# A change to a kernel

A Trainium2 kernel in raw Bass. Each change is traced through the code before it is run; then its result is given, and at the end why.

## The inputs

From the reference program:

~~~python
D_MODEL = 1024
BATCH = 1
SEQ = 256
DEPTH = 2
N_MIXERS = 2
N_RET = (DEPTH + 1) // 2
N_LRU = DEPTH // 2
RET_HEADS = D_MODEL // 256
RET_DK = 256
RET_DV = 2 * RET_DK
RET_QK_W = RET_HEADS * RET_DK
RET_V_W = RET_HEADS * RET_DV
RET_CHUNK = 128
ROPE_BASE = 10000.0
LRU_WIDTH = 1536
LRU_BLOCK = 256
LRU_BLOCKS = LRU_WIDTH // LRU_BLOCK
LRU_CONV = 4
LRU_C = 8.0
D_FF = ((8 * D_MODEL // 3 + 255) // 256) * 256
NORM_EPS = 1e-6
DEPTH_2 = 1
GRID_W = 64
CTX_LEN = 256
D_SSD = D_MODEL
SSD_HEADDIM = 64
SSD_HEADS = D_SSD // SSD_HEADDIM
SSD_GROUPS = 4
SSD_HEADS_PER_GROUP = SSD_HEADS // SSD_GROUPS
SSD_STATE = 128
CONV_W = 5
CHUNK = 128
CONV_DIM = D_SSD + 2 * SSD_GROUPS * SSD_STATE
D_FOURIER = D_MODEL // 2
FOURIER_GROUPS = 4
FOURIER_CH = D_FOURIER // FOURIER_GROUPS
D_MIX = D_SSD + D_FOURIER
D_PROJ = D_SSD + CONV_DIM + 2 * SSD_HEADS + D_FOURIER
N_EXPERT_GROUPS = 4
EXPERTS_PER_GROUP = 8
N_EXPERTS = N_EXPERT_GROUPS * EXPERTS_PER_GROUP
TOP_K_INNER = 2
def setup_inputs(seed=0):
    out = dict(first_inputs(seed))
    for name, value in second_inputs(seed + 1).items():
        if name != "x":
            out[name + "_2"] = value
    return out
def setup_inputs(seed=0):
    import zlib
    import numpy as np
    out = dict(_drawn_inputs(seed))
    spreads = {}
    factors = {'lru_gate_b': 14.461,
     'ctx_2': 4.232,
     'norm1_2': 2.885,
     'conv_b_2': 8.0,
     'd_skip_2': 200.0,
     'ssd_norm_2': 3.546,
     'b_rg_2': 21.957,
     'b_re_2': 18.345,
     'norm2_2': 3.251}
    for name, (base, spread) in spreads.items():
        noise = np.random.default_rng([zlib.crc32(name.encode()), seed]).standard_normal(out[name].shape)
        drawn = base * np.exp(spread * noise) if base else spread * noise
        out[name] = jnp.asarray(drawn.astype(out[name].dtype))
    for name, factor in factors.items():
        out[name] = (out[name] * factor).astype(out[name].dtype)
    return out
~~~

## The kernel

This version passes the check below. Parts that the changes do not touch are left out, as marked.

~~~python
from contextlib import ExitStack
import numpy as np
import concourse.bass as bass
from concourse import mybir
F32 = mybir.dt.float32
F32R = mybir.dt.float32r
I32 = mybir.dt.int32
ALU = mybir.AluOpType
ACT = mybir.ActivationFunctionType
AX_X = mybir.AxisListType.X
P = 128
T = 256
D = 1024
KD = D // P
# ... lines 15 to 35 left out
BPC = 8
# ... lines 37 to 39 left out
ROT = 6
# ... lines 41 to 134 left out
    yield "row", 0
    yield "row", 1
    yield "states", 0
    yield "row", 2
    yield "row", 3
    for pair in range(SH // 2):
        if pair % 2 and pair + 1 < SH // 2:
            yield "cb", (pair + 1) // 2
        if pair + 2 < SH // 2:
            yield "row", 2 * pair + 4
            yield "row", 2 * pair + 5
        yield "y", pair
for _kind, _i in head_order():
    if _kind == "states":
        _tiles("state", SG_)
    else:
        _seq.append((_kind, _i))
_tiles("mix_out", 4)
_tiles("route", 1)
_tiles("t_tok", 4)
_seq.append(("route", 1))
for _n, _item in enumerate(_seq):
    TILE[_item] = _n
GATHER0 = [TILE["route", 1] % ROT, ROT - TILE["route", 1] % ROT]
assert GATHER0 in ([2, 4], [4, 2])
def two_blocks(nc, a, out):
    ctx = ExitStack()
    with ctx:
        def sb(name, shape, dt=F32):
            x = ctx.enter_context(nc.sbuf_tensor(name, shape, dt))
            base[name] = nc.sbuf_base - 4 * int(np.prod(shape[1:]))
            return x
        def over(of, off, name, *dims):
            return nc.alloc_sbuf_tensor_at(name, [P, *dims], F32R, offset=base[of] + 4 * off)
        def sem(name):
            return ctx.enter_context(nc.semaphore(name))
        ps = ctx.enter_context(nc.psum_tensor("ps", [P, 8, 512], F32))
        base = {}
        ring = [sb(f"ring{s}", [P, UNIT]) for s in range(RING)]
        X = sb("X", [P, KD, T])
        ones = sb("ones", [P, P])
        ident = sb("ident", [P, P])
        upper = sb("upper", [P, P])
        iota = sb("iota", [P, CAP])
        vec = sb("vec", [P, NVEC])
        cst = sb("cst", [P, 2560])
        lr2 = sb("lr2", [P, 2, T])
        mod = sb("mod", [P, 6 * KD, 2])
        coef = sb("coef", [P, 3, KD])
        csil = sb("csil", [P, KD, STRIP])
        act2 = sb("act2", [P, 2, 512])
        small = sb("small", [P, 640])
        rounds = sb("rounds", [P, 1], I32)
        a_lat = sb("a_lat", [ND, T])
        wdt = sb("wdt", [P, KD, ND])
        HM = sb("HM", [P, 2 * KD, T])
        SQ = sb("SQ", [P, KD, T])
        work = sb("work", [P, 13888])
        H, M = HM[:, 0:KD, :], HM[:, KD:2 * KD, :]
        flat_hm = HM[:, :, :].rearrange("p a b -> p (a b)")
        flat_sq = SQ[:, :, :].rearrange("p a b -> p (a b)")
        flat_cst = cst[:, :]
        lnb, rstd = lr2[:, 0, :], lr2[:, 1, :]
        def cut(v, *dims):
            if len(dims) == 1:
                return v
            if len(dims) == 2:
                return v.rearrange("p (a b) -> p a b", b=dims[1])
            return v.rearrange("p (a b c) -> p a b c", b=dims[1], c=dims[2])
        def at(off, *dims, of=None):
            return cut((work if of is None else of)[:, off:off + int(np.prod(dims))], *dims)
        def col(name, i=0, n=1, rows=P):
            return vec[0:rows, VOFF[name][0] + i:VOFF[name][0] + i + n]
        q, k, v, sg = at(0, HEADS * 2, T), at(2048, HEADS * 2, T), at(4096, 2, HEADS * DV), at(8192, KV, T)
        rope_tmp = at(12288, 2, 512)
        sT = at(3072, 2, 384, of=flat_hm)
        on = at(0, 4, 512, of=flat_sq)
        ost = at(0, 8, 6, of=small)
        omv = at(48, 8, 2, of=small)
        rtok = small[:, 80:82]
        osd, ors = small[:, 64:72], small[:, 72:80]
        rcos, rsin = cst[:, 0:512], cst[:, 512:1024]
        decay = at(1024, HEADS, 384, of=flat_cst)
        in_hi, in_lo = over("HM", KD * T, "in_hi", KD, T), over("SQ", 0, "in_lo", KD, T)
        hid_hi, hid_lo = over("work", 0, "hid_hi", KF, T), over("work", KF * T, "hid_lo", KF, T)
        w_at = [("ring5", 0), ("ring5", 2 * CHUNK), ("HM", 0)]
        w_hi = [over(of, off, f"w_hi{n}", CHUNK) for n, (of, off) in enumerate(w_at)]
        w_lo = [over(of, off + CHUNK, f"w_lo{n}", CHUNK) for n, (of, off) in enumerate(w_at)]
        sg_hi, sg_lo = over("work", 0, "sg_hi", KV, T), over("work", 8192, "sg_lo", KV, T)
        MIX0 = CHUNK_AT["mix_out"][0]
        def set_of(n):
            return (n - MIX0) % SPLIT if n >= MIX0 else n % SPLIT
        def part_hi(n):
            return w_hi[set_of(n)]
        def part_lo(n):
            return w_lo[set_of(n)]
        def set_free(n):
            return MIX0 if MIX0 <= n < MIX0 + SPLIT else n - SPLIT + 1
        sq2, scaled_up = at(6180, KD, T), at(13312, 2, T)
        upad, uc, gy, li = at(0, KL, LPAD + T), at(3108, KL, T), at(6180, KL, T), at(9256, KL, T)
        la = at(0, KL, T)
        lr_tail = at(12328, KL - KD, T)
        sp4, nsp4 = small[:, 96:96 + KL], small[:, 108:108 + KL]
        lsp = at(120, 3, KL, of=small)
        half_bias = small[:, 504:504 + 2 * KL]
        go_hi, go_lo = over("work", 0, "go_hi", KL, T), over("work", 9256, "go_lo", KL, T)
        def r_tiles(i, n=1):
# ... lines 242 to 247 stand in the diff
        def xs_both(m):
            lo, hi = m % 4 * T, 1536 + m * T
            return at(lo, 2, hi - lo)[:, :, 0:T]
        xs_tok, b_tok = at(5632, 4, D), at(9728, 2, KB * P)
        mix = at(10752, KX + FG, T)
        h0 = at(0, SG_, 512, of=flat_sq)
        dtx, dtc = act2[0:ND, :, 0:T], lr2[0:ND, :, :]
        dta, dtb, scr = (x[0:ND] for x in (at(1024, 2, T), at(10752, 2, T), at(2048, 2, T, of=flat_cst)))
        wfour = act2[:, :, T:2 * T]
        spec = at(2048, 2, T, of=flat_cst)
        elog, sneg, stot = small[0:ND, 161:162], small[0:ND, 160:161], small[0:ND, 162:163]
        tok6 = at(256, 6, ND, of=small)
        a_lo, a_hi = (x[0:ND] for x in (over("lr2", 0, "a_lo", T), over("lr2", T, "a_hi", T)))
        one_of = over("csil", 4 * (NG + NE), "pick", ND)[0:ND]
        xw = cut(ring[SLOT[DENSE - 1]][:, :], 4, D)
        decm = at(0, 4, 768, of=flat_hm)
        ce_at = [at(3072 + 512 * i, 512, of=flat_hm) for i in range(2)] + [at(512 * i, 512, of=flat_cst) for i in range(2)]
        xf, xb = xs_tok[:, 0:2, :], xs_tok[:, 2:4, :]
        cbx = at(0, 2, 2, 384)
        ysq = [at(9728, 512), at(10240, 512), at(2048, 512, of=flat_cst), at(0, 512, of=flat_sq)]
        ccs = cst[:, 0:256]
        clx, slx = at(256, 2, T, of=flat_cst), at(768, 2, T, of=flat_cst)
        smask = at(1280, 2, 384, of=flat_cst)
        zz = at(0, 2, 512)
        four = f"ring{FOUR_SLOT}"
        four_hi, four_lo = over(four, 0, "four_hi", FG, T), over(four, FG * T, "four_lo", FG, T)
        y_hi, y_lo = over("work", 5632, "y_hi", KX, T), over("work", 7680, "y_lo", KX, T)
        rstd_tok, dev_tok = small[:, 452:454], small[:, 454:456]
        shift_bias = small[:, 456:456 + NG + NE]
        csil_flat = csil[:, :, :].rearrange("p a b -> p (a b)")
        wdt_flat = wdt[:, :, :].rearrange("p a b -> p (a b)")
        wr = [cut(x[:, 0:4 * (NG + NE)], 4, NG + NE) for x in (csil_flat, wdt_flat)]
        t_hi, t_lo = over("HM", KD * T, "t_hi", 2, D), over("work", 11600, "t_lo", 2, D)
        logits = at(288, 2, NG + NE)
        posP, gateP = at(7360, NE // 4 + 1, 8), at(7432, NE // 4 + 1, 8)
        msk, gw, pos1 = at(512, 2, NE), at(576, 2, NE), at(640, 2, NE)
        rt = at(704, 24, 64)
        S2, SGb, SGt = over("work", 2240, "S2", 2, 2, T), at(3264, 2, 2, T), over("work", 4288, "SGt", 2, T)
        xg = at(7504, 2, KD, T)
        gs, hs, hT = at(4800, FE), at(5312, FE), at(6848, KE, P)
        yp_hi, yp_lo = over("work", 5824, "yp_hi", D), over("HM", 0, "yp_lo", D)
        gcol = at(448, 2, 1, of=small)
        slot_full = [sem(f"slot_full{i}") for i in range(RING)]
        x_in = [sem(f"x_in{j}") for j in range(4)]
        first_in = [sem(f"first_in{j}") for j in range(4)]
        slot_used = [sem(f"slot_used{i}") for i in range(RING)]
        bank_full = [sem(f"bank_full{i}") for i in range(ROT)]
        bank_read = [sem(f"bank_read{i}") for i in range(ROT)]
        s = {n: sem(n) for n in (
            "ld_vec", "rtok_full", "rtok_ready", "g_ready", "gate_hi", "gate_lo",  "ld_glob", "ld_ret", "ld_ssd", "ld_ctx", "ld_wdt", "ld_wfour", "ld_route", "four_hi_ready", "y_hi_ready", "y_lo_ready", "dev_ready", "rtk_ready", "bias_ready",
            "ones_set", "csil_zero", "csil_ready", "w_hi_ready", "w_lo_ready", "chunk_used", "in_hi_ready", "in_lo_ready",
            "sq_ready", "osq_ready", "osum_ready", "sum_ready", "silu_ready", "hid_ready", "gy_ready", "pool_ready", "pool_step", "stats_full", "rstd_ready", "scaled_ready", "h_ready", "x_ready", "rope_done",
            "on_ready", "omv_ready", "osd_ready", "pads_zero", "uc_ready", "tap_ready", "lsp_dve", "lsp_act", "a_ready",
            "th_ready", "lsq_arg", "lsq_ready", "g_done", "go_hi_ready", "go_ready", "mod_full", "wt_ready", "ctx_sum", "ctx_full", "ctx_dev", "ctx_rstd", "ctx_v", "ctx_w", "ctx_hi_ready", "ctx_lo_ready", "coef_ready", "wdt_hi_ready", "wdt_lo_ready", "center_ready", "x_mod",
            "dt_dve", "dt_act", "dt_ready", "xw_ready", "xd_ready", "rl_ready", "cl_ready", "ce_ready", "dec_ready",
            "m_ready", "y_ready", "exp_arg", "exp_ready", "msk_ready", "count_full", "route_ready", "moe_init",
            "eq_ready", "sel_ready", "gath_full", "xg_ready", "sc_full", "sc_free", "gu_full", "gs_ready",
            "hs_ready", "ht_full", "ht_ready", "y_full", "yp_ready", "ylo_ready", "thi_ready", "gcol_ready", "out_done", "held_in", "dve_step", "act_step", "a_hi_ready", "a_split", "gain_ready", "last_dve")}
        def bank(t):
            return ps[:, t % ROT, :]
        def down_bank(col, cols):
            return (4, 5, 0, 1)[col // cols]
        def await_room(pe, t):
            if t >= ROT:
                pe.wait_ge(bank_read[t % ROT], t // ROT)
        def await_full(eng, t):
            eng.wait_ge(bank_full[t % ROT], t // ROT + 1)
        def await_read(eng, t):
            eng.wait_ge(bank_read[t % ROT], t // ROT + 1)
        def chunks_by(name, j):
            first, count = CHUNK_AT[name]
            if name == "ret_v":
                return first + 4 * (j + 1) + 2
            if name == "ret_out" or name.startswith("ffn_out"):
                return min(first + -(-2 * (j + 1) * (KV if name == "ret_out" else KF) // BPC) + 2, CHUNK_AT["mix_out"][0])
            if name in OUTER and j < 4:
                return first + 10 + j // 2
            upto = first + 2 * (j + 1) + 2
            return min(upto, first + count) if name == "lru_y" else upto
        def await_unit(eng, u):
# ... lines 328 to 408 left out
        def _(pool):
# ... lines 410 to 424 left out
            pool.dma_start(cst[:, :], a["ret_cst"]).then_inc(s["ld_ret"], 16)
# ... lines 426 to 446 left out
            for j in range(4):
                pool.wait_ge(s["ctx_hi_ready"], 2 * j + 2)
                pool.tensor_tensor(out=ctx_lo[:, 2 * j:2 * j + 2, :], in0=cx[:, 2 * j:2 * j + 2, :],
                                   in1=ctx_hi[:, 2 * j:2 * j + 2, :].bitcast(F32), op=ALU.subtract).then_inc(s["ctx_lo_ready"], 1)
# ... lines 451 to 455 left out
            pool.dma_start(cst[:, 0:2048], a["ssd_cst"]).then_inc(s["ld_ssd"], 16)
            pool.dma_start(wr[1], a["wroute"][:, 4:8, :]).then_inc(s["ld_route"], 16)
            await_full(pool, TILE["ssd_z", 3])
            for h in range(SH):
# ... lines 460 to 463 left out
                pool.tensor_tensor(out=cut(ce_at[h % 4], 2, T), in0=cut(act2[:, h % 2, :], 2, T), in1=cg, op=ALU.mult).then_inc(
                    s["ce_ready"], 1)
            for j in (1, 2):
                pool.wait_ge(s["sq_ready"], 4 * 6 + j + 1)
                settle(pool.tensor_tensor(out=SQ[:, 0:2, :], in0=SQ[:, 0:2, :], in1=SQ[:, 2 * j:2 * j + 2, :], op=ALU.add))
            pool.tensor_tensor(out=SQ[:, 0, :], in0=SQ[:, 0, :], in1=SQ[:, 1, :], op=ALU.add).then_inc(s["sum_ready"], 1)
        @block.tensor
        def _(pe):
# ... lines 472 to 478 left out
            def mm(o, l, r, start, stop, inc=None):
                i = pe.matmul(o, l, r, start=start, stop=stop)
                if left:
                    assert inc is None
                    i.then_inc(left.pop(), 1)
                elif inc is not None:
                    i.then_inc(inc, 1)
                return i
            def gemm(name, tile, mtiles, ktiles, src, ready=None, cols=T, per=2, first_block=0, first_tile=0):
                for m in range(mtiles):
# ... lines 489 to 491 left out
                    for c in range(ktiles):
# ... lines 493 to 498 left out
                        mm(bank(t)[:, (m % per) * cols:(m % per + 1) * cols], gemm.w[:, (b % BPU) * P:(b % BPU + 1) * P],
                           src(c), c == 0, c == ktiles - 1, bank_full[t % ROT] if last else None)
# ... lines 501 to 511 left out
            def split_gemm(name, mtiles, ktiles, hi, lo, ready=None, tile=None, first_m=0, unit=weights):
                for m in range(first_m, mtiles):
# ... lines 514 to 516 left out
                    for c in range(ktiles):
# ... lines 518 to 525 left out
                        wh, wl = (w[:, b % BPC * P:(b % BPC + 1) * P] for w in (part_hi(n), part_lo(n)))
                        o = bank(t)[:, (m % 2) * T:(m % 2 + 1) * T]
                        mm(o, wh, hi[:, c, :], c == 0, False)
                        mm(o, wh, lo[:, c, :], False, False)
                        mm(o, wl, hi[:, c, :], False, c == ktiles - 1,
                           bank_full[t % ROT] if c == ktiles - 1 and m % 2 == 1 else None)
            def outer_gemm(name, i, after):
                for c in range(KD):
# ... lines 534 to 538 left out
                    for m in range(BPC):
# ... lines 540 to 542 left out
                        wh, wl = (w[:, m * P:(m + 1) * P] for w in (part_hi(n), part_lo(n)))
                        o = bank(t)[:, (m % 2) * T:(m % 2 + 1) * T]
                        mm(o, wh, in_hi[:, c, :], c == 0 and m % 2 == 0, False)
                        mm(o, wh, in_lo[:, c, :], False, False)
                        mm(o, wl, in_hi[:, c, :], False, c == KD - 1 and m % 2 == 1,
                           bank_full[t % ROT] if c == KD - 1 and m % 2 == 1 else None)
                    after(c)
            def mod_rows(i):
# ... lines 551 to 556 left out
                for c in range(KD):
                    rows = slice(c % strips * STRIP, (c % strips + 1) * STRIP)
                    mm(bank(t)[rows, :], csil[:, c, :], w[:, c * 512:(c + 1) * 512], c < strips, c >= KD - strips,
                       bank_full[t % ROT] if c == KD - 1 else None)
# ... lines 561 to 566 left out
            def norm_sums(squares, bk=STAT):
                for j in range(4):
                    squares(j)
                    for c in (2 * j, 2 * j + 1):
                        mm(ps[:, bk, 0:T], ones[:, :], SQ[:, c, :], c == 0, c == KD - 1,
# ... lines 572 to 574 left out
            def output_sums(i):
                pe.wait_ge(s["osum_ready"], i + 1)
                mm(ps[:, STAT, 0:T], ones[:, :], SQ[:, 0, :], True, False)
                pe.wait_ge(s["osq_ready"], 4 * i + 4)
                for c in (KD - 2, KD - 1):
                    mm(ps[:, STAT, 0:T], ones[:, :], SQ[:, c, :], False, c == KD - 1,
# ... lines 581 to 595 left out
            def turned(t, srcs, last=True):
                for n, src in enumerate(srcs):
                    i = pe.transpose(bank(t)[:, n * P:(n + 1) * P], src, ident[:, :])
                i.then_inc(bank_full[t % ROT], 1)
            pe.wait_ge(s["ones_set"], 1)
            next_input(0, "ret_g", ())
            split_gemm("ret_g", KV, KD, in_hi, in_lo, tile="g", first_m=BPC)
# ... lines 603 to 606 left out
            for h in range(HEADS):
# ... lines 608 to 610 left out
                for c in range(KD):
# ... lines 612 to 616 left out
                    wh, wl = (w[:, c % 2 * 512:(c % 2 + 1) * 512] for w in (part_hi(n), part_lo(n)))
                    for tau in range(2):
                        xh, xl = (x[:, c, tau * P:(tau + 1) * P] for x in (in_hi, in_lo))
                        mm(bank(t + tau), xh, wh, c == 0, False)
                        mm(bank(t + tau), xl, wh, False, False)
                        mm(bank(t + tau), xh, wl, False, c == KD - 1, bank_full[(t + tau) % ROT] if c == KD - 1 else None)
            split_gemm("ret_q", KD, KD, in_hi, in_lo, tile="q")
            split_gemm("ret_k", KD, KD, in_hi, in_lo, tile="k")
            def scores(h):
# ... lines 626 to 630 left out
                for c in range(2):
                    mm(bank(t)[:, T:T + P], k[:, 2 * h + c, P:T], q[:, 2 * h + c, P:T], c == 0, c == 1,
                       bank_full[t % ROT] if c == 1 else None)
            def values(h):
# ... lines 635 to 638 left out
                mm(bank(t0), sT[:, h % 2, 0:P], v[:, 0, h * DV:(h + 1) * DV], True, True, bank_full[t0 % ROT])
                await_room(pe, t1)
                mm(bank(t1), sT[:, h % 2, P:T], v[:, 0, h * DV:(h + 1) * DV], True, False)
                mm(bank(t1), sT[:, h % 2, T:T + P], v[:, 1, h * DV:(h + 1) * DV], False, True, bank_full[t1 % ROT])
# ... lines 643 to 655 left out
            def ffn(layer):
                split_gemm(f"ffn_in{layer}", 14, KD, in_hi, in_lo, first_m=BPC)
# ... lines 658 to 660 left out
                split_gemm(f"ffn_in{layer}", 2 * KF, KD, in_hi, in_lo, first_m=14)
# ... lines 662 to 665 left out
            split_gemm("lru_u", KL, KD, in_hi, in_lo, first_m=BPC)
            split_gemm("lru_y", KL, KD, in_hi, in_lo)
            chunk_end()
            for n in range(KL // 2):
# ... lines 670 to 672 left out
                for gate in range(2):
                    t = TILE["lru_gate", 2 * n + gate]
                    await_room(pe, t)
                    for m in range(2):
                        for c in range(2):
                            b = ((n % 3) * 2 + gate) * 4 + m * 2 + c
                            mm(bank(t)[:, m * T:(m + 1) * T], w[:, b * P:(b + 1) * P], uc[:, 2 * n + c, :], c == 0,
                               c == 1, bank_full[t % ROT] if m == 1 and c == 1 else None)
                if n == 2:
                    mod_rows(5)
                if n == 4:
                    mod_cols(5)
            mod_rows(6)
            mod_rows(7)
            mod_cols(6)
            for m in range(0, KD, 2):
                await_room(pe, TILE["lru_out", m // 2])
            for n in range(3):
                w = weights("lru_out", n)
                if n == 0:
                    pe.wait_ge(s["g_done"], 1)
                else:
                    pe.wait_ge(s["go_ready"], n)
                for b in range(4 * KD):
                    c, m = (b // KD, b % KD) if n < 2 else (b % 4, b // 4)
                    t = TILE["lru_out", m // 2]
                    o = bank(t)[:, m % 2 * T:(m % 2 + 1) * T]
                    if n == 0:
                        mm(o, w[:, b * P:(b + 1) * P], uc[:, c, :], c == 0 and m % 2 == 0, False)
                        continue
                    ch = CHUNK_AT["lru_out"][0] + 4 * (n - 1) + b // BPC
                    if b % BPC == 0:
                        chunk_begin(ch)
                    wh, wl = (x[:, b % BPC * P:(b % BPC + 1) * P] for x in (part_hi(ch), part_lo(ch)))
                    last = n == 2 and c == 3 and m % 2 == 1
                    mm(o, wh, go_hi[:, 4 * n + c, :], False, False)
                    mm(o, wh, go_lo[:, 4 * n + c, :], False, False)
                    mm(o, wl, go_hi[:, 4 * n + c, :], False, last, bank_full[t % ROT] if last else None)
                if n == 0:
                    mod_cols(7)
            next_input(3, "ffn_in1", (8, 9))
            ffn(1)
            chunk_end()
            output_sums(3)
            mod_rows(10)
            mod_rows(11)
            def release(name, i):
                left.append(slot_used[SLOT[UNIT_AT[name, i]]])
            pe.wait_ge(s["ctx_lo_ready"], 4)
            split_gemm("ctx_b", 2, KD, ctx_hi, ctx_lo, unit=lambda name, i: weights("ssd_b", 0))
            mod_cols(10)
            mod_cols(11)
            split_gemm("ctx_b", 3, KD, ctx_hi, ctx_lo, first_m=2)
            pe.wait_ge(s["sum_ready"], 5)
            mm(ps[:, STAT, 0:T], ones[:, :], sq2[:, 0, :], True, True, s["stats_full"])
            split_gemm("ctx_b", KB, KD, ctx_hi, ctx_lo, first_m=3)
            def steps_of(half, hi, lo):
                t = TILE["ssd_dt", 0]
                for c in range(KD):
                    o = bank(t)[0:ND, half * T:(half + 1) * T]
                    mm(o, wdt_hi[:, c, :], hi[:, c, :], c == 0, False)
                    mm(o, wdt_hi[:, c, :], lo[:, c, :], False, False)
                    mm(o, wdt_lo[:, c, :], hi[:, c, :], False, c == KD - 1,
                       bank_full[t % ROT] if half and c == KD - 1 else None)
            def both(m):
                t, n = TILE["ssd_xs", m], CHUNK_AT["ssd_xs"][0] + m
                await_room(pe, t)
                if m == KX // 2:
                    await_unit(pe, UNIT_AT["ssd_xs", 1])
                    release("ssd_xs", 0)
                chunk_begin(n)
                o = bank(t)
                if m == 0:
                    for c in range(KD):
                        wh, wl = (w[:, c * P:(c + 1) * P] for w in (part_hi(n), part_lo(n)))
                        mm(o[:, 0:T], wh, ctx_hi[:, c, :], c == 0, False)
                        mm(o[:, 0:T], wh, ctx_lo[:, c, :], False, False)
                        mm(o[:, 0:T], wl, ctx_hi[:, c, :], False, False)
                    for c in range(KD):
                        pe.wait_ge(s["in_lo_ready"], KD * 4 + c + 1)
                        wh, wl = (w[:, c * P:(c + 1) * P] for w in (part_hi(n), part_lo(n)))
                        mm(o[:, T:2 * T], wh, in_hi[:, c, :], False, False)
                        mm(o[:, T:2 * T], wh, in_lo[:, c, :], False, False)
                        mm(o[:, T:2 * T], wl, in_hi[:, c, :], False, c == KD - 1,
                           bank_full[t % ROT] if c == KD - 1 else None)
# ... lines 758 to 769 stand in the diff
                await_room(pe, t)
                x = xs_both(m)
                turned(t, [x[:, n, tau * P:(tau + 1) * P] for n in range(2) for tau in range(2)])
            def turn_b(j):
                pe.wait_ge(s["wt_ready"], j + 1)
                t = TILE["turn_b", j]
                await_room(pe, t)
                turned(t, [b_ctx[:, 2 * j + n, tau * P:(tau + 1) * P] for tau in range(2) for n in range(2)])
            await_room(pe, TILE["ssd_dt", 0])
            pe.wait_ge(s["wdt_lo_ready"], 1)
            steps_of(0, ctx_hi, ctx_lo)
            await_unit(pe, UNIT_AT["ssd_xs", 0])
            for m in range(KX):
                both(m)
                if m == 0:
                    steps_of(1, in_hi, in_lo)
                if m < TURN_LAG:
                    turn_b(m)
                else:
                    turn(m - TURN_LAG)
            for j in range(KB // 2):
                split_gemm("ssd_b", 2 * j + 2, KD, in_hi, in_lo, first_m=2 * j, unit=lambda name, i: release("ssd_xs", 1))
                turn(KX - TURN_LAG + j)
            await_unit(pe, UNIT_AT["ssd_c", 0])
            split_gemm("ssd_c", KB, KD, in_hi, in_lo, unit=lambda name, i: release("ssd_b", 0))
            def dft_in(g):
                t = TILE["dft", 3 * g]
                await_room(pe, t)
                if g == 0:
                    await_read(pe, TILE["ssd_f", 1])
                for tau in range(2):
                    mm(bank(t)[:, tau * 256:(tau + 1) * 256], mix[:, KX + g, tau * P:(tau + 1) * P], ccs, True, True,
                       bank_full[t % ROT] if tau == 1 else None)
            def dft_tokens(g):
                t = TILE["dft", 3 * g + 1]
                await_room(pe, t)
                await_read(pe, TILE["dft", 3 * g])
                for n, (tau, part, tab) in enumerate(((0, 0, clx), (1, 0, clx), (0, 1, slx), (1, 1, slx))):
                    lo = tau * 256 + part * P
                    mm(bank(t)[:, 0:T], zz[:, g % 2, lo:lo + P], tab[:, tau, :], n == 0, n == 3,
                       bank_full[t % ROT] if n == 3 else None)
            def dft_out(g):
                t = TILE["dft", 3 * g + 2]
                await_room(pe, t)
                await_read(pe, TILE["dft", 3 * g + 1])
                mm(bank(t)[:, 0:T], wfour[:, g // 2, g % 2 * P:(g % 2 + 1) * P], spec[:, g % 2, :], True, True,
                   bank_full[t % ROT])
            def gate_tile(j):
                split_gemm("ssd_z", 2 * j + 2, KD, in_hi, in_lo, first_m=2 * j)
            split_gemm("ssd_f", FG, KD, in_hi, in_lo)
            pe.wait_ge(s["ld_ssd"], 16)
            gate_tile(0)
            dft_in(0)
            dft_in(1)
            gate_tile(1)
            t = TILE["dt_tok", 0]
            await_room(pe, t)
            pe.wait_ge(s["dt_ready"], 1)
            for n, src in enumerate((a_lat[:, 0:P], a_lat[:, P:T], dtx[:, 1, 0:P], dtx[:, 1, P:T],
                                     dtx[:, 0, 0:P], dtx[:, 0, P:T])):
                i = pe.transpose(bank(t)[:, n * ND:(n + 1) * ND], src, ident[0:ND, 0:ND])
            i.then_inc(bank_full[t % ROT], 1)
            dft_tokens(0)
            dft_tokens(1)
            dft_in(2)
            dft_in(3)
            gate_tile(2)
            pe.wait_ge(s["ld_route"], 32)
            t = TILE["shift", 0]
            await_room(pe, t)
            for c in range(KD):
                mm(bank(t)[:, 0:NG + NE], mod[:, 3 * KD + c, 0:1].to_broadcast([P, P]), wr[c // 4][:, c % 4, :], c == 0,
                   c == KD - 1, bank_full[t % ROT] if c == KD - 1 else None)
            pe.wait_ge(s["ld_wfour"], 16)
            dft_out(0)
            dft_out(1)
            dft_tokens(2)
            dft_tokens(3)
            gate_tile(3)
            dft_out(2)
            dft_out(3)
            chunk_end()
            def carried_states():
# ... lines 853 to 856 left out
                for g in range(SG_):
                    t = TILE["state", g]
                    await_room(pe, t)
                    for d in range(2):
                        for tau in range(2):
                            mm(bank(t)[:, d * 256:(d + 1) * 256], b_tok[:, tau, g * P:(g + 1) * P],
                               xw[:, 2 * d + tau, g * 256:(g + 1) * 256], tau == 0, tau == 1,
                               bank_full[t % ROT] if d == 1 and tau == 1 else None)
# ... lines 865 to 870 left out
            for kind, i in head_order():
# ... lines 872 to 875 left out
                elif kind == "cb":
                    t = TILE["cb", i]
                    await_room(pe, t)
                    for j in range(2):
                        mm(bank(t)[:, j * T:(j + 1) * T], b_lat[:, i, j * P:(j + 1) * P], c_lat[:, i, :], True, True,
                           bank_full[t % ROT] if j == 1 else None)
                elif kind == "row":
                    t = TILE["row", i]
                    await_room(pe, t)
                    for d in range(2):
# ... lines 886 to 888 left out
                        mm(bank(t)[:, d * T:(d + 1) * T], one, a_lo[:, :], False, True,
                           bank_full[t % ROT] if d == 1 else None)
                else:
# ... lines 892 to 899 left out
                    for part in range(6):
                        for h in (2 * i, 2 * i + 1):
# ... lines 902 to 911 left out
                            mm(bank(t)[rows, cols], x, y, part == 0, part == 5,
                               bank_full[t % ROT] if part == 5 and h % 2 else None)
                    if i % 2 and i > 1:
                        y_sums(i // 2 - 1)
            def logits(j):
                t = TILE["route", 0]
                await_read(pe, TILE["mix_out", j])
                for tau in range(2):
                    for c in (2 * j, 2 * j + 1):
                        last = tau == 1 and c == KD - 1
                        mm(bank(t)[:, tau * 64:tau * 64 + NG + NE], X[:, c, tau * P:(tau + 1) * P], wr[c // 4][:, c % 4, :],
                           tau == 0 and c == 0, last, bank_full[t % ROT] if last else None)
# ... lines 924 to 927 left out
            for b in range(KD * (KX + FG)):
# ... lines 929 to 939 left out
                wh, wl = (w[:, b % BPC * P:(b % BPC + 1) * P] for w in (part_hi(n), part_lo(n)))
# ... lines 941 to 948 left out
                mm(o, wh, xh, c == KX and m % 2 == 0, False)
                mm(o, wh, xl, False, False)
                mm(o, wl, xh, False, last, bank_full[t % ROT] if last else None)
# ... lines 952 to 958 left out
            for tau in range(2):
                for n, c in enumerate((0, KD - 2, KD - 1)):
                    mm(ps[:, STAT, T + tau:T + tau + 1], SQ[:, c, tau * P:(tau + 1) * P], ones[:, 0:1], n == 0, n == 2,
# ... lines 962 to 972 left out
            mm(bank(t)[:, NE:2 * NE], upper[:, :], msk[:, 1, :], False, True, bank_full[t % ROT])
# ... lines 974 to 976 left out
            def held_rows(i):
                if i < 5:
                    return cst[:, i * FE:(i + 1) * FE]
# ... lines 980 to 1093 left out
        def _(act):
# ... lines 1095 to 1109 left out
            def squares(src, ready):
                for j in range(4):
                    ready(j)
                    fn(pairs(SQ, j), pairs(src, j), ACT.Square, s["sq_ready"])
# ... lines 1114 to 1126 left out
            def next_input(i, name, units):
# ... lines 1128 to 1131 left out
                for j in range(4):
                    for c in (2 * j, 2 * j + 1):
# ... lines 1134 to 1137 left out
                        fn(in_hi[:, c, :], X[:, c, :], ACT.Identity, s["in_hi_ready"], scale=col("norm_g", 2 * i * KD + c))
# ... lines 1139 to 1151 left out
            def mixer_out(name, before=None):
                for j in range(4):
# ... lines 1154 to 1159 left out
                    fn(pairs(SQ, j), bank(t), ACT.Square, s["osq_ready"])
# ... lines 1161 to 1180 left out
            def input_hi(i):
                for c in range(KD):
                    act.wait_ge(s["h_ready"], KD * i + c + 1)
                    fn(in_hi[:, c, :], H[:, c, :], ACT.Copy, s["in_hi_ready"])
# ... lines 1185 to 1190 left out
            fn(csil[:, :, 0:2], cut(col("c", 0, 2 * KD), KD, 2), ACT.Silu, s["csil_ready"])
# ... lines 1192 to 1224 left out
            def context_hi(j):
# ... lines 1226 to 1230 left out
                for c in (2 * j, 2 * j + 1):
                    fn(ctx_hi[:, c, :], cx[:, c, :], ACT.Copy, s["ctx_hi_ready"])
# ... lines 1233 to 1250 left out
            for j in range(KL // 2):
# ... lines 1252 to 1254 left out
                fn(upad[:, 2 * j:2 * j + 2, LPAD:], cut(bank(t), 2, T), ACT.Copy, bank_read[t % ROT])
# ... lines 1256 to 1335 left out
            def center_both(m):
                t = TILE["ssd_xs", m]
                await_full(act, t)
                fn(xs_both(m), cut(bank(t), 2, T), ACT.Identity, s["center_ready"], scale=col("conv_w", CPAD * 16 + m),
# ... lines 1340 to 1345 left out
            def turned_b(j):
                t = TILE["turn_b", j]
                await_full(act, t)
                fn(b_tok[:, :, 2 * j * P:(2 * j + 2) * P], cut(bank(t), 2, 2 * P), ACT.Copy, bank_read[t % ROT])
            def turned_tile(m):
                t = TILE["turn", m]
                await_full(act, t)
                fn(xs_tok[:, :, m * P:(m + 1) * P], cut(bank(t), 4, P), ACT.Copy, bank_read[t % ROT])
# ... lines 1354 to 1361 left out
            for c in range(KD):
                act.wait_ge(s["scaled_ready"], c + 1)
                fn(SQ[:, c, :], SQ[:, c, :], ACT.Identity, s["x_mod"], scale=coef[:, 1, c:c + 1], bias=mod[:, c, 0:1])
                if c:
                    act.wait_ge(s["x_mod"], c)
                    fn(in_hi[:, c - 1, :], SQ[:, c - 1, :], ACT.Copy, s["in_hi_ready"])
# ... lines 1368 to 1370 left out
            fn(in_hi[:, KD - 1, :], SQ[:, KD - 1, :], ACT.Copy, s["in_hi_ready"])
# ... lines 1372 to 1492 left out
            for j in range(4):
                weights_hi(min(CHUNKS, MIX0 + 10 + j))
                await_read(act, TILE["mix_out", j])
                fn(pairs(SQ, j), pairs(X, j), ACT.Square, s["sq_ready"])
# ... lines 1497 to 1547 left out
        def _(dve):
# ... lines 1549 to 1597 left out
            def output_squares(i, lo):
                for j in (1, 2):
                    lo(j)
                    dve.wait_ge(s["osq_ready"], 4 * i + j + 1)
                    settle(tt(SQ[:, 0:2, :], SQ[:, 0:2, :], SQ[:, 2 * j:2 * j + 2, :], ADD))
                tt(SQ[:, 0, :], SQ[:, 0, :], SQ[:, 1, :], ADD, s["osum_ready"])
# ... lines 1604 to 1611 left out
            def remainder(i, c):
                dve.wait_ge(s["in_hi_ready"], KD * i + c + 1)
                stt(in_lo[:, c, :], X[:, c, :], gain_of(2 * i)(c), in_hi[:, c, :].bitcast(F32), MUL, SUB, s["in_lo_ready"])
# ... lines 1615 to 1653 left out
            for j in range(8):
# ... lines 1655 to 1658 left out
                tt(sg[:, 2 * j:2 * j + 2, :], cut(bank(t), 2, T), rstd2, MUL, bank_read[t % ROT])
# ... lines 1660 to 1674 left out
            tt(cut(rcos, 2, T), cut(rcos, 2, T), rstd2, MUL)
            settle(tt(cut(rsin, 2, T), cut(rsin, 2, T), rstd2, MUL))
# ... lines 1677 to 1704 left out
            def gated(h):
                for tau in range(2):
# ... lines 1707 to 1711 left out
                    tt(g4, g4, cut(bank(t), 4, P), MUL, bank_read[t % ROT])
            def gate_lo(h):
                for tau in range(2):
                    t = TILE[f"t{h}", tau]
                    dve.wait_ge(s["gate_hi"], 2 * h + tau + 1)
                    hi, lo = (x[:, 4 * h:4 * h + 4, tau * P:(tau + 1) * P] for x in (sg_hi, sg_lo))
                    tt(lo, sg[:, 4 * h:4 * h + 4, tau * P:(tau + 1) * P], hi.bitcast(F32), SUB, s["gate_lo"])
# ... lines 1719 to 1725 left out
            def modulated(lo, hi):
                bm = col("b_mod", lo, hi - lo).unsqueeze(2).to_broadcast([P, hi - lo, 2])
                return tt(mod[:, lo:hi, :], ps[:, MODB, 2 * lo:2 * hi].rearrange("p (a b) -> p a b", b=2), bm, ADD)
# ... lines 1729 to 1733 left out
            def ffn(layer):
                for j in range(KF // 2):
                    tg, tu = TILE[f"ffn_in{layer}", 2 * j], TILE[f"ffn_in{layer}", 2 * j + 1]
                    hid, hi = cut(act2[:, j % 2, :], 2, T), hid_hi[:, 2 * j:2 * j + 2, :]
# ... lines 1738 to 1747 left out
                    tt(hid, cut(bank(tg), 2, T), rstd2, MUL, bank_read[tg % ROT])
                    weights_lo(chunks_by(f"ffn_in{layer}", 2 * j + 1))
                    await_full(dve, tu)
                    tt(scaled_up, cut(bank(tu), 2, T), rstd2, MUL, bank_read[tu % ROT])
# ... lines 1752 to 1754 left out
                    settle(dve.tensor_copy(hi, hid))
                    tt(hid_lo[:, 2 * j:2 * j + 2, :], hid, hi.bitcast(F32), SUB, s["hid_ready"])
# ... lines 1757 to 1812 left out
            def taps(t, dsts, srcs, kinds, step=None):
                order = [kk for kk in range(CONV) if kk != CPAD]
                for kk in order if step is None else order[step:step + 1]:
                    d = kk - CPAD
                    lo, hi = max(0, -d), T - max(0, d)
                    for n, (o, x, m) in enumerate(zip(dsts, srcs, kinds)):
                        o2 = o[..., lo:hi]
                        last = kk == order[-1] and n == len(dsts) - 1
                        i = stt(o2, x[..., lo + d:hi + d], col("conv_w", kk * 16 + m), o2, MUL, ADD,
# ... lines 1822 to 1825 left out
            def taps_both(m):
# ... lines 1827 to 1829 left out
                taps(t, [xs_both(m)], [cut(bank(t), 2, T)], [m])
# ... lines 1831 to 1850 left out
            normed(8, lambda c: X[:, c, :], lambda c: SQ[:, c, :])
            for c in range(KD):
# ... lines 1853 to 1855 left out
                tt(in_lo[:, c, :], SQ[:, c, :], in_hi[:, c, :].bitcast(F32), SUB, s["in_lo_ready"])
# ... lines 1857 to 1861 left out
            for m in range(KX):
                taps_both(m)
                weights_lo(s0 + 8 + m)
                if m == 1:
                    await_full(dve, t_dt)
                    ts(dtx, cut(bank(t_dt)[0:ND, :], 2, T), col("dt_bias", rows=ND), ADD, inc=bank_read[t_dt % ROT])
# ... lines 1868 to 1915 left out
            for d in range(2):
                for tau in range(2):
                    w16 = tok6[:, 4 + tau, d * SH:(d + 1) * SH].unsqueeze(2).to_broadcast([P, SH, SP_])
                    tt(cut(xw[:, 2 * d + tau, :], SH, SP_), cut(xs_tok[:, tau, :], SH, SP_), w16, MUL, s["xw_ready"])
# ... lines 1920 to 1926 left out
            for g in range(FG):
                if g == 2:
                    dve.wait_ge(s["xw_ready"], 4)
                    for d, x in ((0, xf), (1, xb)):
                        for tau in range(2):
                            w16 = tok6[:, 2 + tau, d * SH:(d + 1) * SH].unsqueeze(2).to_broadcast([P, SH, SP_])
                            tt(cut(x[:, tau, :], SH, SP_), cut(xb[:, tau, :], SH, SP_), w16, MUL, s["xd_ready"])
# ... lines 1934 to 2028 left out
            def r2n(i, n):
                return cut(rt[:, i, 0:2 * n], 2, n)
# ... lines 2031 to 2048 left out
            for tau in range(2):
                i = tt(cut(msk[:, tau, :], NG, NJ), og[:, tau, :].unsqueeze(2).to_broadcast([P, NG, NJ]),
# ... lines 2051 to 2064 left out
            stt(pos1[:, :, :], cut(bank(t)[:, 0:2 * NE], 2, NE), 1.0, msk[:, :, :], ADD, MUL, bank_read[t % ROT])
# ... lines 2066 to 2068 left out
            for tau in range(2):
                i = ts(pP[:, tau], cut(pos1[:, tau, :], NE // 4, 4), 1.0, SUB)
# ... lines 2071 to 2081 left out
            def select(lo, tp, count):
                pc, gc = whole(posP, lo), whole(gateP, lo)
                sel = cut(S2[:, tp, :, :].rearrange("p a b -> p (a b)"), 8, CAP)
                tt(sel, iota8, pc, EQ, s["eq_ready"])
                dve.wait_ge(s["eq_ready"], count)
                tt(cut(SGb[:, tp, :, :].rearrange("p a b -> p (a b)"), 8, CAP), sel.bitcast(F32), gc, MUL, s["sel_ready"])
            tt(cut(S2[:, 0, :, :].rearrange("p a b -> p (a b)"), 8, CAP), iota8, whole(posP, 0), EQ, s["eq_ready"])
# ... lines 2089 to 2099 left out
            for tau in range(2):
                i = tt(cut(gw[:, tau, :], NG, NJ), og[:, tau, :].unsqueeze(2).to_broadcast([P, NG, NJ]),
# ... lines 2102 to 2105 left out
            for tau in range(2):
                i = ts(gP[:, tau], cut(gw[:, tau, :], NE // 4, 4), 1.0, MUL)
# ... lines 2108 to 2117 left out
            tt(cut(SGb[:, 0, :, :].rearrange("p a b -> p (a b)"), 8, CAP),
               cut(S2[:, 0, :, :].rearrange("p a b -> p (a b)"), 8, CAP).bitcast(F32), whole(gateP, 0), MUL, s["sel_ready"])
# ... lines 2120 to 2229 left out
    lo = 2 * HEADS * DK
# ... lines 2231 to 2305 left out
~~~

## The check

Each version is built for the chip and then run in the instruction-level simulator with its race detector on. The run must end, and the outputs must be finite and agree with the reference within bounds. A version can fail by a data race, a semaphore race, a deadlock, NaN or inf, wrong values, a read of memory that it has not written, or a refusal by the build. The simulator fills memory that was never written with NaN and refuses most reads of bytes that still belong to an earlier tile. The race detector takes semaphore waits and drains, with what follows from them, as order. Queue order serves between TensorE's matmuls and transposes, except in the row-tile case below; on another engine it does not order a compute instruction's write after an earlier compute instruction's read, whatever the distance. It also counts as data races, when nothing orders them, two engines on one PSUM bank and 32-partition quadrant, reads included; two matmuls from different row tiles of one tiling mode into one bank and quadrant; and two Pool instructions in which different Q7 cores both read or both write the same 16 partitions, the cores being counted from each operand's start partition. A wait on an engine's compute instruction covers its earlier compute instructions. Most reads of SBUF or PSUM bytes last written under another tensor's name are refused, padding included.

## Change 1, to the kernel above

~~~diff
--- before.py
+++ after.py
@@ -242,6 +242,9 @@
             return M[:, i:i + n, :] if i < KD else lr_tail[:, i - KD:i - KD + n, :]
         sqc, cx = at(11264, KD, T), at(0, KD, T, of=flat_cst)
         ctx_hi, ctx_lo = over("work", 11264, "ctx_hi", KD, T), over("cst", 0, "ctx_lo", KD, T)
+        hi_rows = (base["work"] - base["HM"]) // (4 * T) + 11264 // T - KD
+        in_ctx_hi = over("HM", KD * T, "in_ctx_hi", hi_rows + KD, T)
+        ctx_in_lo = over("cst", 0, "ctx_in_lo", 2, (base["SQ"] - base["cst"]) // 4)
         wdt_hi, wdt_lo = over("work", 1024, "wdt_hi", KD, ND), over("work", 1280, "wdt_lo", KD, ND)
         xs_lat, b_lat, c_lat = at(1536, KX, T), at(3584, KB, T), at(4608, KB, T)
         b_ctx = at(4608, KB, T)
@@ -758,12 +761,11 @@
                     return
                 for c in range(KD):
                     wh, wl = (w[:, c * P:(c + 1) * P] for w in (part_hi(n), part_lo(n)))
-                    mm(o[:, 0:T], wh, ctx_hi[:, c, :], c == 0, False)
-                    mm(o[:, 0:T], wh, ctx_lo[:, c, :], False, False)
-                    mm(o[:, T:2 * T], wh, in_hi[:, c, :], False, False)
-                    mm(o[:, T:2 * T], wh, in_lo[:, c, :], False, False)
-                    mm(o[:, 0:T], wl, ctx_hi[:, c, :], False, False)
-                    mm(o[:, T:2 * T], wl, in_hi[:, c, :], False, c == KD - 1, bank_full[t % ROT] if c == KD - 1 else None)
+                    hi, lo = in_ctx_hi[:, c:c + hi_rows + 1:hi_rows, :], ctx_in_lo[:, :, c * T:(c + 1) * T]
+                    two = cut(o, 2, T)
+                    mm(two[:, ::-1, :], wh, hi, c == 0, False)
+                    mm(two, wh, lo, False, False)
+                    mm(two[:, ::-1, :], wl, hi, False, c == KD - 1, bank_full[t % ROT] if c == KD - 1 else None)
             def turn(m):
                 pe.wait_ge(s["wt_ready"], KB // 2 + m + 1)
                 t = TILE["turn", m]
~~~

### Trace

1. The diff, hunk by hunk.
   - Hunk 1 adds `hi_rows`, a number from `base["work"]`, `base["HM"]`, T and KD. It adds the F32R tensor `in_ctx_hi` over HM from float 2048, and the F32R tensor `ctx_in_lo` over cst from float 0. Neither has a memory of its own.
   - Hunk 2 is in `both(m)` for m other than 0. Six 256-column matmuls per c become three 512-column ones. They touch bank `t % ROT`, the weights `part_hi(n)` and `part_lo(n)`, the two new names and `bank_full[t % ROT]`.

2. Does `hi_rows` land on the right bytes? The order of allocation is HM, SQ, work. HM holds 16*256 = 4096 floats and SQ holds 8*256 = 2048. The distance is 6144 floats or 24576 bytes, and 24576/1024 = 24. Next, 11264 // 256 = 44, so `hi_rows` = 24 + 44 - 8 = 60. Row 0 starts at HM float 2048, which is `in_hi` row 0. Row 60 starts at HM float 2048 + 15360 = 17408, and `ctx_hi` starts at 6144 + 11264 = 17408. The geometry is exact.

3. Bounds and slices of `in_ctx_hi[:, c:c + hi_rows + 1:hi_rows, :]`. At c = 0 the slice 0:61:60 gives rows 0 and 60. At c = 4, 4:65:60 gives 4 and 64. At c = 7, 7:68:60 gives 7 and 67, and the tensor has 68 rows. Its end is HM float 2048 + 17408 = 19456, below the end of work at 6144 + 13888 = 20032. The step is 15360 elements, which fits a signed 16-bit field; the Trainium skill's page "SBUF — State Buffer" says a step of 32768 does not. Dim 0 still steps partitions only.

4. `ctx_in_lo` is [P, 2, (base["SQ"] - base["cst"]) // 4]. Row 0 starts at cst, where `ctx_lo` lies, and row 1 starts at SQ, where `in_lo` lies, by construction. The span holds cst 2560, lr2 512, mod 96, coef 24, csil, act2 1024, small 640, rounds 1, a_lat 256, wdt and HM 4096. With ND and STRIP near 32 this is about 9700 floats. That step fits 16 bits, and the second row ends inside work. The slice `c * T:(c + 1) * T` runs 0:256 at c = 0 and 1792:2048 at c = 7, inside the 2048 floats of each low part. No neighbour is touched.

5. Are the halves swapped? In `hi`, element 0 is the input and element 1 the context. The output `two[:, ::-1, :]` takes element 0 to columns 256:512 and element 1 to 0:256. The old code put context in `o[:, 0:T]` and the input in `o[:, T:2 * T]`, the same result. `lo` has context first and the output is `two` in forward order, also the same. The reversed output starts at byte 1024 of the bank, steps -256 then 1, and stays in that one bank with 512 columns, the limit for a matmul. The mapping is right. Whether the slicing accepts `::-1` is not decided by a printed line.

6. Accumulation flags. Previously the start at c == 0 covered columns 0:256 only and the other half relied on clear bits. Now the c == 0 matmul covers all 512 columns with start set, which clears the bank's bits and overwrites both halves. Later products have start False and add. The Trainium skill's page "PSUM — Partial Sum Buffer" gives the zero region as the whole 2 KiB bank on the quadrants written, so both halves start clean. The final matmul of c = 7 has stop and increments `bank_full[t % ROT]` once, as before. The count is unchanged.

7. Ordering. Trip m = 0 keeps its branch and returns: it reads `ctx_hi`, `ctx_lo`, `in_hi` and `in_lo` with `pe.wait_ge(s["in_lo_ready"], KD * 4 + c + 1)`, up to 40 at c = 7. Those waits stand ahead of m = 1 on the same queue. `in_lo` is written after `in_hi` is waited on by the DVE, so both are complete. For the context, `steps_of(0, ctx_hi, ctx_lo)` and the `ctx_b` products come earlier. No wait was removed, so no race arises from the move.

8. Under which names were these bytes written? `in_hi` is written by `fn(in_hi[:, c - 1, :], SQ[:, c - 1, :], ACT.Copy, s["in_hi_ready"])` and, for c = 7, by `fn(in_hi[:, KD - 1, :], ...)`. `in_lo` is written by `tt(in_lo[:, c, :], SQ[:, c, :], in_hi[:, c, :].bitcast(F32), SUB, s["in_lo_ready"])`. `ctx_hi` is written by `fn(ctx_hi[:, c, :], cx[:, c, :], ACT.Copy, s["ctx_hi_ready"])`, and `ctx_lo` by `pool.tensor_tensor(out=ctx_lo[:, 2 * j:2 * j + 2, :], ...)`. Every writer uses an old name.

9. `over` calls `nc.alloc_sbuf_tensor_at(name, ...)`, so "in_ctx_hi" and "ctx_in_lo" are separate tensors with their own names, not views of the old handles. The diff adds no write through either. The check refuses most reads of bytes last written under another tensor's name. Does the printed kernel depend on such reads elsewhere? The printed split parts read back what was stored under the same handle: `in_hi[:, c, :].bitcast(F32)`, `ctx_hi[...].bitcast(F32)`, `hi.bitcast(F32)` of `sg_hi`, `sel.bitcast(F32)` of `S2`. A float32 view of HM or work would serve as well if names did not matter. The bitcasts agree with the rule.

10. First trip that meets it: m = 0 uses the old names. At m = 1, c = 0, the matmul with `hi` reads rows 0 and 60 of "in_ctx_hi", bytes owned by "in_hi" and "ctx_hi". This happens on every schedule. The next matmul would do the same through "ctx_in_lo" on bytes of "ctx_lo" and "in_lo".

11. Weighing. Addresses, halves, flags, waits and increments all come out right, so wrong values and races have no support. A build objection to the reversed slice is possible but no line shows one. The certain fault is the read through two names that nobody writes. The forecast is a refused read in the simulator at the first changed matmul of `both(1)`.

Verdict before the run: it reads memory that it has not written, or goes out of bounds (chance of passing: 10 in 100).

### Result

The version read memory that it had not written, or went out of bounds.

~~~text
RuntimeError: Attempt to read data for sbuf tensor in_ctx_hi_65 (id: 47) accessed memory that's potentially conflicting with
  - in_hi_49 (line 168, 
~~~

## Trying a fix

Step 9 found it: the message refuses `in_ctx_hi_65` because its bytes were written as `in_hi_49`; it is cut after "line 168". `ctx_in_lo` has the same slip. Writers and readers must share one handle, so the four parts become views of the two wide tensors.

~~~diff
--- before.py
+++ after.py
@@ -216,5 +216,8 @@
         rcos, rsin = cst[:, 0:512], cst[:, 512:1024]
         decay = at(1024, HEADS, 384, of=flat_cst)
-        in_hi, in_lo = over("HM", KD * T, "in_hi", KD, T), over("SQ", 0, "in_lo", KD, T)
+        hi_rows = (base["work"] - base["HM"]) // (4 * T) + 11264 // T - KD
+        in_ctx_hi = over("HM", KD * T, "in_ctx_hi", hi_rows + KD, T)
+        ctx_in_lo = over("cst", 0, "ctx_in_lo", 2, (base["SQ"] - base["cst"]) // 4)
+        in_hi, in_lo = in_ctx_hi[:, 0:KD, :], cut(ctx_in_lo[:, 1, 0:KD * T], KD, T)
         hid_hi, hid_lo = over("work", 0, "hid_hi", KF, T), over("work", KF * T, "hid_lo", KF, T)
         w_at = [("ring5", 0), ("ring5", 2 * CHUNK), ("HM", 0)]
@@ -242,8 +245,5 @@
             return M[:, i:i + n, :] if i < KD else lr_tail[:, i - KD:i - KD + n, :]
         sqc, cx = at(11264, KD, T), at(0, KD, T, of=flat_cst)
-        ctx_hi, ctx_lo = over("work", 11264, "ctx_hi", KD, T), over("cst", 0, "ctx_lo", KD, T)
-        hi_rows = (base["work"] - base["HM"]) // (4 * T) + 11264 // T - KD
-        in_ctx_hi = over("HM", KD * T, "in_ctx_hi", hi_rows + KD, T)
-        ctx_in_lo = over("cst", 0, "ctx_in_lo", 2, (base["SQ"] - base["cst"]) // 4)
+        ctx_hi, ctx_lo = in_ctx_hi[:, hi_rows:hi_rows + KD, :], cut(ctx_in_lo[:, 0, 0:KD * T], KD, T)
         wdt_hi, wdt_lo = over("work", 1024, "wdt_hi", KD, ND), over("work", 1280, "wdt_lo", KD, ND)
         xs_lat, b_lat, c_lat = at(1536, KX, T), at(3584, KB, T), at(4608, KB, T)
~~~

Every write and read of the four parts now goes through `in_ctx_hi` or `ctx_in_lo`, at unchanged addresses, so the owner of the bytes matches in `both(m)` and elsewhere. No memory, wait or count changes. The risks are a left-out line that needs a tensor handle rather than a view, and the reversed output, whose execution the first fault may have hidden. Other views in the kernel are sliced the same way, so passing is likely. Chance of passing: 82 in 100.

The patched version passed the check.

By the diff, writers and readers of the four parts now share `in_ctx_hi` or `ctx_in_lo`; the run shows that the check then accepts the reads and that the reversed output gives agreeing values. The patched version was not run on a chip. The patch only quiets the naming check: addresses, matmuls, waits and counts are those of the failing version. It gives up no overlap and no part of the change. The printed code shows no other place to mend.

## Why change 1 failed

The deciding rule comes from the check: most reads of bytes last written under another tensor's name are refused. Before the change, the six matmuls of `both(m)` read the four parts by the names under which they were written, which protected them. By the code's arithmetic a chip would read the intended bytes: only the checker objects. A chip run of either version: not run.

The trace in hindsight. The forecast was right. Steps 8 to 10 decided it, and they hold.

Recounted: 24 + 44 - 8 = 60 rows, row 60 at float 17408, end at 19456 below 20032, last wait value 40.

Step 5 left open whether `::-1` is accepted. The patched version keeps that line and passed, so build and simulator accept it and the values agree. Step 4's span of about 9700 floats rested on an assumed size for ND and STRIP, whose definitions are left out; the pass supports the span but does not print it.

To carry over. When a merged read gets its own overlaid tensor, check that the producers write through that same tensor; matching addresses are not enough for this simulator.
